# A change to a kernel

A Trainium2 kernel in Tile. Each change is traced through the code before it is run; then its result is given, and at the end why.

## The inputs

From the reference program:

~~~python
D_MODEL = 1024
BATCH = 1
SEQ = 1024
DEPTH = 2
CHUNK = 64
Q_BLOCK = 128
RMS_EPS = 1e-6
LN_EPS = 1e-5
ROPE_THETA = 500000.0
ROPE_FRACTION = 4
DIFF_HEADS = D_MODEL // 256
DIFF_HEAD_DIM = 64
DIFF_WIDTH = DIFF_HEADS * 2 * DIFF_HEAD_DIM
CONV_CHANNELS = D_MODEL - DIFF_WIDTH
CONV_WIDTH = 31
SSM_CHANNELS = D_MODEL // 4
SSM_GROUP = 16
SSM_GROUPS = SSM_CHANNELS // SSM_GROUP
SSM_STATE = 64
DT_MIN = 1e-3
DT_MAX = 1e-1
MLA_V_DIM = 128
MLA_HEADS = (D_MODEL - SSM_CHANNELS) // MLA_V_DIM
MLA_NOPE_DIM = 128
MLA_ROPE_DIM = 64
MLA_Q_RANK = D_MODEL // 4
MLA_KV_RANK = D_MODEL // 8
MLA_ROPE_THETA = 10000.0
D_FF = -(-8 * D_MODEL // (3 * 256)) * 256
EVEN_IN = 3 * DIFF_WIDTH + 2 * CONV_CHANNELS
ODD_IN = SSM_CHANNELS + MLA_Q_RANK + MLA_KV_RANK + MLA_ROPE_DIM
kernel_name = 'chunk_causal_hybrid_diffattn_conformer_s5_mla'
~~~

The reference program's inputs, by name, type and shape:

~~~text
x: float32 [1, 1024, 1024]
l0_mix_pre: float32 [1024]
l0_mix_post: float32 [1024]
l0_w_in: float32 [1024, 2560]
l0_lambda_q1: float32 [64]
l0_lambda_k1: float32 [64]
l0_lambda_q2: float32 [64]
l0_lambda_k2: float32 [64]
l0_subln: float32 [128]
l0_dw_w: float32 [31, 512]
l0_dw_b: float32 [512]
l0_conv_ln_g: float32 [512]
l0_conv_ln_b: float32 [512]
l0_w_out: float32 [1024, 1024]
l0_ffn_pre: float32 [1024]
l0_ffn_post: float32 [1024]
l0_w_gate: float32 [1024, 2816]
l0_w_up: float32 [1024, 2816]
l0_w_down: float32 [2816, 1024]
l1_mix_pre: float32 [1024]
l1_mix_post: float32 [1024]
l1_w_in: float32 [1024, 704]
l1_a_re: float32 [16, 64]
l1_a_im: float32 [16, 64]
l1_log_dt: float32 [16]
l1_b_re: float32 [16, 64, 16]
l1_b_im: float32 [16, 64, 16]
l1_c_re: float32 [16, 16, 64]
l1_c_im: float32 [16, 16, 64]
l1_d_skip: float32 [16, 16]
l1_w_glu: float32 [256, 256]
l1_b_glu: float32 [256]
l1_q_norm: float32 [256]
l1_w_uq: float32 [256, 1152]
l1_kv_norm: float32 [128]
l1_w_ukv: float32 [128, 1536]
l1_w_out: float32 [1024, 1024]
l1_ffn_pre: float32 [1024]
l1_ffn_post: float32 [1024]
l1_w_gate: float32 [1024, 2816]
l1_w_up: float32 [1024, 2816]
l1_w_down: float32 [2816, 1024]
~~~

## The kernel

This version passes the check below. Parts that the changes do not touch are left out, as marked.

~~~python
import math
from contextlib import ExitStack
import numpy as np
import concourse.bass as bass
import concourse.tile as tile
from concourse import mybir
from concourse.masks import make_identity
from concourse._compat import with_exitstack
F32 = mybir.dt.float32
F32R = mybir.dt.float32r
BF16 = mybir.dt.bfloat16
AF = mybir.ActivationFunctionType
# ... lines 13 to 16 left out
DRAM = bass.MemoryType.DRAM
P = 128
S = 1024
D = 1024
HALF = 512
NF = 22
ND = 8
RMS_EPS = 1e-6
LN_EPS = 1e-5
CW = 31
NEG = -1.0e30
MAGIC = 12582912.0
TWO_PI = (6.28125, 1.9350051879882812e-3, 3.0199159819898705e-7)
class Carve:
    def __init__(self, pool, n):
        self.bases = [pool.tile([P, 1024], F32, tag=t, name=f"carve{i}") for i, t in zip(range(n), ("wl", "wh", "raw", "wl"))]
        self.used = [0] * n
        self.tags = {}
    def tile(self, shape, dtype, tag, name, bufs=1):
        n = math.prod(shape[1:])
        if tag not in self.tags:
            cuts = []
            for _ in range(bufs):
                b = next(i for i, u in enumerate(self.used) if u + n <= 1024)
                cuts.append((b, self.used[b]))
                self.used[b] += n
            self.tags[tag] = [cuts, 0, n]
        rec = self.tags[tag]
        assert n <= rec[2]
        b, o = rec[0][rec[1] % len(rec[0])]
        rec[1] += 1
        t = self.bases[b][0:shape[0], o:o + n]
        if dtype != F32:
            t = t.bitcast(dtype)
        if len(shape) > 2:
            d = "abcd"[:len(shape) - 1]
            t = t.rearrange(f"p ({' '.join(d)}) -> p {' '.join(d)}", **{k: v for k, v in zip(d[1:], shape[2:])})
        return t
class Trunk:
    def __init__(self, ctx, tc, io):
        self.ctx, self.tc, self.nc, self.io = ctx, tc, tc.nc, io
        nc = self.nc
        self.const = ctx.enter_context(tc.tile_pool(name="const", bufs=1))
        self.wp = ctx.enter_context(tc.tile_pool(name="wp", bufs=5))
        self.yp = ctx.enter_context(tc.tile_pool(name="yp", bufs=2))
        self.pp = ctx.enter_context(tc.tile_pool(name="pp", bufs=2, space=PSUM))
        self.dr = ctx.enter_context(tc.tile_pool(name="dr", bufs=1, space=DRAM))
        c = self.const
        self.ident = c.tile([P, P], F32, name="ident")
        make_identity(nc, self.ident)
        self.ones = c.tile([P, P], F32, name="ones")
        nc.gpsimd.memset(self.ones, 1.0)
        self.mhalf = c.tile([P, 1], F32, name="mhalf")
        nc.gpsimd.memset(self.mhalf, -0.5)
        self.tmp = ctx.enter_context(tc.tile_pool(name="tmp", bufs=4))
        self.small = ctx.enter_context(tc.tile_pool(name="small", bufs=4))
        self.h1 = io["o_h1"] if "o_h1" in io else self.dr.tile([S, D], F32, name="h1")
        self.h2 = io["o_h2"] if "o_h2" in io else self.dr.tile([S, D], F32, name="h2")
        self.h3 = io["o_h3"] if "o_h3" in io else self.dr.tile([S, D], F32, name="h3")
        self.part = self.dr.tile([S, D], F32, name="part")
    def ob(self, name):
        self.flip = not getattr(self, "flip", False)
        return self.pp.tile([P, HALF], F32, tag="o" if self.flip else "f", name=name, bufs=1)
    def col(self, ap, n, name):
        t = self.const.tile([P, n], F32, name=name)
        self.nc.sync.dma_start(t, ap)
        return t
    def unit(self, src):
        nc = self.nc
        raw = self.wp.tile([P, 1024], F32, tag="raw", name="raw")
        nc.sync.dma_start(raw, src)
        hi = self.wp.tile([P, 1024], F32R, tag="wh", name="wh")
        nc.scalar.copy(hi, raw)
        lo = self.wp.tile([P, 1024], F32R, tag="wl", name="wl")
        nc.gpsimd.tensor_tensor(lo, raw, hi.bitcast(F32), op=ALU.subtract)
        return hi, lo
    def rstd(self, ss, n, eps):
        nc = self.nc
        r = self.small.tile([P, 1], F32, tag="rstd", name="rstd")
        nc.gpsimd.tensor_scalar(r, ss, 1.0 / n, eps, op0=ALU.mult, op1=ALU.add)
        nc.gpsimd.tensor_tensor(r, r, self.mhalf, op=ALU.pow)
        return r
    def sumsq(self, a):
        ss = self.small.tile([P, 1], F32, tag="ss", name="ss")
        junk = self.tmp.tile([P, D], BF16, tag="t", name="junk")
        if len(a.shape) == 3:
# ... lines 103 to 116 left out
    def x_tiles(self, xp, n=2):
        return [xp.tile([P, 4, 2, HALF], F32R, tag="x", name="xt") for _ in range(n)]
    def xs(self, X, d, lo=0, hi=HALF):
        t = X[d // 4]
        return t[:, d % 4, 0, lo:hi], t[:, d % 4, 1, lo:hi]
    def proj_cm(self, ps, W, X):
        wh, wl = W
        for d in range(ND):
            c = slice(d * P, (d + 1) * P)
            self.mm3(ps, (wh[:, c], wl[:, c]), self.xs(X, d), d == 0, d == ND - 1)
# ... lines 127 to 129 left out
    def first_norm(self, x, X, pool):
        nc = self.nc
        rows = []
        for tb in range(8):
            r = pool.tile([P, D], F32, tag="nt", name="nt", bufs=5)
            nc.sync.dma_start(r, x[tb * P:(tb + 1) * P, :])
            rows.append(r)
# ... lines 137 to 140 left out
        for tb, r in enumerate(rows):
# ... lines 142 to 146 left out
    def sandwich(self, acc, tb, res, hout, gpost, gpre, r, eng):
        nc = self.nc
        v3 = lambda t: t.rearrange("p (k c) -> p k c", k=2) if len(t.shape) == 2 else t
# ... lines 150 to 156 left out
        if gpre is not None:
            rs = self.sumsq(r)
            nc.vector.scalar_tensor_tensor(acc, r, rs, v3(gpre), op0=ALU.mult, op1=ALU.mult)
    def to_T(self, xn, X, b):
        nc = self.nc
        for q in range(2):
# ... lines 163 to 166 left out
            hi = X[q][:, :, 0, b * P:(b + 1) * P]
            nc.scalar.copy(hi, tr)
            nc.vector.tensor_tensor(X[q][:, :, 1, b * P:(b + 1) * P], tr, hi.bitcast(F32), op=ALU.subtract)
    def conv(self, X, first, pool):
# ... lines 171 to 173 left out
        Y = self.yp.tile([P, 4, S], F32, tag="y", name="yconv")
        for cc in range(4):
            wa, wg = first if cc == 0 else [self.unit(io["w_in0"][2 * cc + k]) for k in range(2)]
            cu = pool.tile([P, CW - 1 + S], F32, tag="cu", name="cu", bufs=2)
# ... lines 178 to 202 left out
    def conv_norm(self, Y, hf):
# ... lines 204 to 206 left out
        s1 = self.tmp.tile([P, HALF], F32, tag="t", name="s1")
# ... lines 208 to 212 left out
        s2 = self.tmp.tile([P, HALF], F32, tag="t", name="s2")
        for c in range(4):
# ... lines 215 to 218 left out
            else:
                sq = self.tmp.tile([P, HALF], F32, tag="t", name="sq")
                nc.scalar.activation(sq, y, AF.Square)
                nc.gpsimd.tensor_tensor(s2, s2, sq, op=ALU.add)
        yield
        r = self.rstd_a(s2, 512, LN_EPS)
        yield
# ... lines 226 to 231 left out
        yield
# ... lines 233 to 244 left out
    def rstd_b(self, r, tag="tr"):
# ... lines 246 to 249 left out
        rs = self.tmp.tile([P, HALF], F32, tag="t", name="rsb")
        nc.scalar.copy(rs, rb)
        return rs
    def rope_cm(self, ps, cos, sin, pool, eng):
        nc = self.nc
        raw = pool.tile([P, HALF], F32, tag="rr", name="rr", bufs=2)
        nc.scalar.copy(raw, ps)
        sw = pool.tile([P, HALF], F32, tag="rw", name="rw", bufs=1)
        nc.sync.dma_start(sw[0:64, :], raw[64:128, :])
        nc.sync.dma_start(sw[64:128, :], raw[0:64, :])
        eng.tensor_tensor(raw, raw, cos, op=ALU.mult)
        eng.tensor_tensor(sw, sw, sin, op=ALU.mult)
        eng.tensor_tensor(raw, raw, sw, op=ALU.add)
        return raw
    def qk0(self, X, Yc, pool):
        nc, io = self.nc, self.io
        cos = pool.tile([P, S], F32, tag="cos", name="cos", bufs=1)
        sin = pool.tile([P, S], F32, tag="sin", name="sin", bufs=1)
        nc.sync.dma_start(cos, io["rope0"][0])
        nc.sync.dma_start(sin, io["rope0"][1])
        self.qk_s = [self.dr.tile([HALF, 2, S], F32, name=f"{n}_s") for n in "qk"]
        self.v_s = self.dr.tile([S, 2, HALF], F32, name="v_s")
        for w, ch in ((0, 1), (0, 2), (1, 1), (1, 2), (0, 3), (1, 3), (0, 0), (1, 0)):
            W = self.unit(io["w_in0"][8 + 4 * w + ch])
# ... lines 274 to 284 left out
    def v0(self, X, Wv, sp):
        nc = self.nc
        for tb in range(8):
            ps = self.ob("psv")
            b = tb % 4
            for d in range(ND):
                wh, wl = Wv[d // 2]
                c = slice((d % 2) * HALF, (d % 2) * HALF + HALF)
                self.mm3(ps, self.xs(X[tb // 4], d, b * P, (b + 1) * P), (wh[:, c], wl[:, c]), d == 0, d == ND - 1)
            hi = sp.tile([P, HALF], F32R, tag="vh", name="vh", bufs=2)
            nc.scalar.copy(hi, ps)
            nc.sync.dma_start(self.v_s[tb * P:(tb + 1) * P, 0, :], hi.bitcast(F32))
            lo = sp.tile([P, HALF], F32R, tag="vl", name="vl", bufs=1)
            nc.vector.tensor_tensor(lo, ps, hi.bitcast(F32), op=ALU.subtract)
            nc.sync.dma_start(self.v_s[tb * P:(tb + 1) * P, 1, :], lo.bitcast(F32))
# ... lines 300 to 319 left out
    def banks(self, n):
        r = []
        for b in range(0, n, HALF):
            w = min(HALF, n - b)
            r.append((b, max(w, 256)))
        return r
    def pv(self, hf, Wt, offs, V, pool):
# ... lines 327 to 329 left out
        for i in range(ni):
            j0 = max(0, i - 4 * hf)
            lo = min(j0 * P, 256)
# ... lines 333 to 337 left out
            if j0 * P > lo:
                nc.gpsimd.memset(pt[:, :, lo:j0 * P].bitcast(F32), 0.0)
            nc.scalar.copy(pt[:, 0, v], tr[:, v])
            nc.vector.tensor_tensor(pt[:, 1, v], tr[:, v], pt[:, 0, v].bitcast(F32), op=ALU.subtract)
            self.mm3(o[:, lo:HALF], (V[0][:, i, :], V[1][:, i, :]), (pt[:, 0, lo:HALF], pt[:, 1, lo:HALF]), i == 0, i == ni - 1)
        return o
    def slots(self, n):
        ring = iter(range(10 ** 6))
        def take(name):
            k = next(ring) % n
            p = next(p for top, p in self.rings if k < top)
            return p.tile([P, S], F32R, tag=f"b{k}", name=name, bufs=1)
        return take
    def head0_qk(self, h, take):
# ... lines 352 to 354 left out
        for c in range(2 * h, 2 * h + 2):
            m, hi, lo = take("bm"), take("bh"), take("bl")
            for t, src in ((m, (k[c][0], k[c][1])), (hi, (q[c][0],) * 2), (lo, (q[c][1],) * 2)):
                nc.sync.dma_start(t[0:64, :].bitcast(F32), src[0])
                nc.sync.dma_start(t[64:128, :].bitcast(F32), src[1])
            M.append(m)
            Q.append((hi, lo))
        return Q, M
    def head0_v(self, h, take):
        V = []
        for k in range(2):
            t = take("bv").rearrange("p (b e) -> p b e", b=8)
            self.nc.sync.dma_start(t.bitcast(F32), self.v_s[:, k, h * P:(h + 1) * P].rearrange("(b p) e -> p b e", p=P))
            V.append(t)
        return V
    def attn0(self, first, v0, take, wpool, mid, units, fill):
# ... lines 371 to 373 left out
        for h in range(4):
            for hf in range(2):
                st = self.sm0(h, hf, *cur[:2], wpool)
                if h == 0 and hf == 1:
                    v0()
                    pool = mid()
                    Y = self.yp.tile([P, 4, S], F32, tag="y", name="yattn")
# ... lines 381 to 386 left out
                if prev is not None:
                    o = self.pv0(prev, pool)
                if last is not None:
                    self.post0(*last, Y)
                if o is not None:
                    post = self.post0a(prev, o)
                prev = (*st, cur)
# ... lines 394 to 400 left out
    def sm0(self, h, hf, Q, M, pool):
# ... lines 402 to 406 left out
        for jj in range(4):
# ... lines 408 to 411 left out
            p1 = pool.tile([P, S], F32, tag="p1", name="p1", bufs=2)
            for c in range(2):
                ps = self.pp.tile([P, S], F32, tag="big", name="pss")
# ... lines 415 to 422 left out
            offs.append(off)
            off += n
        return h, hf, Wt, offs, sums
    def pv0(self, st, pool):
        h, hf, Wt, offs, sums, V = st
# ... lines 428 to 431 left out
    def post0a(self, st, o):
        nc = self.nc
        sums = st[4]
        sq = self.tmp.tile([P, HALF], F32, tag="t", name="osq")
# ... lines 436 to 438 left out
        return st, o, self.rstd_a(sq, P, s0)
    def post0(self, st, o, r, Y):
        h, hf = st[0], st[1]
        rs = self.rstd_b(r)
        self.nc.vector.scalar_tensor_tensor(Y[:, h, hf * HALF:(hf + 1) * HALF], o, self.sub8, rs, op0=ALU.mult, op1=ALU.mult)
    def w_out(self, Y, units, tb, pool, psum, jb=2):
# ... lines 445 to 450 left out
        for c in range(2):
            cs = slice(c * HALF, (c + 1) * HALF)
            ps = psum("psw")
            for k in range(n):
                wh, wl = units[k]
                self.mm3(ps, (jt[:, k, 0, :], jt[:, k, 1, :]), (wh[:, cs], wl[:, cs]), k == 0, k == n - 1)
            yield cs, ps
# ... lines 458 to 464 left out
    def w_out_last(self, Y, src, res, hout, gpost, gpre, G, pool, fin=None):
# ... lines 466 to 468 left out
        for tb in range(8):
# ... lines 470 to 474 left out
            done.append(a)
            if tb == 0 and fin is not None:
                fin()
            if tb >= 2:
                G.to_T(done[tb - 2], tb - 2)
            if tb == 6:
                G.pre(0, 0)
        G.pre(0, 1)
        G.to_T(done[6], 6)
        G.pre(1, 0)
        G.to_T(done[7], 7)
        G.pre(1, 1)
# ... lines 487 to 515 left out
    def reduce_angle(self, r, x, k):
        v = self.nc.vector
        v.tensor_scalar(k, x, 1.0 / (2 * math.pi), MAGIC, op0=ALU.mult, op1=ALU.add)
# ... lines 519 to 530 left out
    def s5_prep(self, pool):
# ... lines 532 to 537 left out
        sm = lambda n, sh=(P, 8): pool.tile(list(sh), F32, tag="p_" + n, name=n, bufs=1)
        big = lambda n: pool.tile([P, 2, 9 * 16], F32, tag="pbig", name=n, bufs=3)
        lam = sm("lam", (P, 3, 8))
        nc.sync.dma_start(lam, io["s5_lam"])
        bm = sm("bm", (P, 2, 8, 16))
        nc.sync.dma_start(bm, io["s5_b"])
        dsk = sm("dsk", (32, 8))
        nc.sync.dma_start(dsk, io["s5_d"])
        eye = sm("eye", (32, 16))
        nc.sync.dma_start(eye, io["s5_eye"])
# ... lines 548 to 575 stand in the diff
        v.tensor_copy(o3(ai), pi[:, :, 1:2])
        v.tensor_tensor(den, lr, lr, op=ALU.mult)
# ... lines 578 to 595 stand in the diff
        px = lambda t, g, n: t[:, g, 0:n].rearrange("p g (s o) -> p g s o", o=1).to_broadcast([P, 2, n, 16])
        hx = lambda t, g, n: t[:, g].rearrange("p g (o h) -> p g o h", o=1).to_broadcast([P, 2, n, 16])
        bz = sm("bz", (P, 2, 8, 32))
        v.memset(bz, 0.0)
        for par in range(2):
            r = slice(par * 64, par * 64 + 64)
            v.tensor_copy(bz[r, :, :, par * 16:par * 16 + 16], bb[r])
        z = self.tmp.tile([P, 4, P], F32, tag="t", name="pz")
        nc.gpsimd.memset(z, 0.0)
        for ch in range(2):
            for par in range(2):
                nc.sync.dma_start(self.T_s[ch][:, :, par, :], z)
        for ch in range(2):
            K = pool.tile([32, 4, P], F32, tag="pK", name="K", bufs=2)
            for h in range(2):
                q2 = slice(2 * h, 2 * h + 2)
# ... lines 612 to 617 stand in the diff
                        nc.tensor.transpose(tr[:, q, ri, :], e[:, q, 0:P], self.ident)
                st = self.tmp.tile([P, 2, 2, P], F32, tag="t", name="pst")
                nc.scalar.copy(st, tr)
# ... lines 621 to 626 stand in the diff
                for q in range(2):
                    for ri, xx in enumerate((xr, xi)):
                        nc.tensor.matmul(kp[:, q, :], bz[:, ri, 4 * ch + 2 * h + q, :], xx[:, q, 0:P], start=ri == 0, stop=ri == 1)
                nc.scalar.copy(K[:, q2], kp)
            g = slice(4 * ch, 4 * ch + 4)
            de = sm("de", (32, 4, 16))
            v.tensor_tensor(de, dsk[:, g].rearrange("p (g o) -> p g o", o=1).to_broadcast([32, 4, 16]), eye.rearrange("p (o h) -> p o h", o=1).to_broadcast([32, 4, 16]), op=ALU.mult)
            v.tensor_tensor(K[:, :, 0:16], K[:, :, 0:16], de, op=ALU.add)
            for s in range(8):
                for par in range(2):
                    sg = 7 - s
# ... lines 638 to 643 stand in the diff
            for h in range(2):
                q2 = slice(2 * h, 2 * h + 2)
                g = slice(4 * ch + 2 * h, 4 * ch + 2 * h + 2)
                w = lambda n: pool.tile([P, 2, P], F32, tag="pbig", name=n, bufs=3)
# ... lines 648 to 658 stand in the diff
        self.z_s = [self.dr.tile([P, 8, P], F32, name=f"z{c}_s") for c in range(2)]
        for ch in (1, 0):
            tl = lambda n, sh, b=1: pool.tile(list(sh), F32, tag=n, name=n, bufs=b)
            UT = tl("UT", (P, 8, P))
            nc.sync.dma_start(UT, self.u_s[ch].rearrange("s (h g) c -> (s h) g c", g=8))
            E = tl("E", (P, 4, 2, P))
            nc.sync.dma_start(E, self.E_s[ch])
            ph = tl("ph", (P, 3, 4, P))
            nc.sync.dma_start(ph, self.ph_s[ch])
            T = tl("T", (P, 4, 2, P))
# ... lines 669 to 707 left out
                    for ri in range(2):
                        nc.tensor.matmul(Y[:, q, par, :], C[:, ri, q, :], Xm[ri][:, q, par, :], start=False, stop=ri == 1)
            z = tl("C", (P, 8, P))
            nc.scalar.activation(z, Y.rearrange("p q r c -> p (q r) c"), AF.Gelu_apprx_tanh)
            nc.sync.dma_start(self.z_s[ch], z)
    def s5_glu(self, Y):
        nc, io = self.nc, self.io
        W = self.unit(io["w_glu"])
        bg = self.col(io["b_glu"], 2, "bglu")
        zt = []
        for ch in range(2):
            z = self.wp.tile([P, S], F32, tag="raw", name="zt")
            nc.sync.dma_start(z.rearrange("p (t c) -> p t c", t=8), self.z_s[ch].rearrange("(t h) g c -> (h g) t c", h=16))
            hi = self.wp.tile([P, S], F32R, tag="wh", name="zh")
            nc.scalar.copy(hi, z)
            lo = self.wp.tile([P, S], F32R, tag="wl", name="zl")
            nc.vector.tensor_tensor(lo, z, hi.bitcast(F32), op=ALU.subtract)
            zt.append((z, (hi, lo)))
        for j in range(2):
            for hf in range(2):
                cs = slice(hf * HALF, (hf + 1) * HALF)
                ps = self.pp.tile([P, HALF], F32, tag="f", name="psgl", bufs=1)
                for i in range(2):
                    c = slice((2 * j + i) * P, (2 * j + i + 1) * P)
                    hl = zt[i][1]
                    self.mm3(ps, (W[0][:, c], W[1][:, c]), (hl[0][:, cs], hl[1][:, cs]), i == 0, i == 1)
                out = Y[:, j, :].rearrange("p (c t) -> p t c", t=8)[:, 4 * hf:4 * hf + 4, :]
                nc.vector.tensor_scalar(out, ps.rearrange("p (t c) -> p t c", c=P), bg[:, j:j + 1], None, op0=ALU.add)
        nc.scalar.activation(Y[:, 0:2, :], Y[:, 0:2, :], AF.Sigmoid)
# ... lines 737 to 739 left out
    def mla_in(self, X, pool, sp, accB, x2a):
        nc, io = self.nc, self.io
        tab = self.yp.tile([P, 4, S], F32, tag="y", name="ropetab")
# ... lines 743 to 746 left out
        self.q1_s = self.dr.tile([768, S], F32, name="q1_s")
        self.k1_s = self.dr.tile([768, S], F32, name="k1_s")
        self.r1_s = self.dr.tile([512, S], F32, name="r1_s")
        self.v1_s = self.dr.tile([S, 768], F32, name="v1_s")
# ... lines 751 to 768 left out
        def c_mm(hf, chs):
            raws, sq = [], None
            for ch in chs:
# ... lines 772 to 775 left out
                q = self.tmp.tile([P, HALF], F32, tag="t", name="csq")
                nc.scalar.activation(q, ps, AF.Square)
                if sq is not None:
                    nc.gpsimd.tensor_tensor(q, q, sq, op=ALU.add)
                raws.append(r)
                sq = q
            return raws, sq
        def c_norm(hf, chs, raws, r4):
            rs = self.rstd_b(r4)
            for ch, r in zip(chs, raws):
# ... lines 786 to 792 left out
        for hf in range(2):
# ... lines 794 to 814 left out
            if hf == 0:
                x2a.close()
    def mla_proj(self, pool, sp, take):
        nc, io = self.nc, self.io
        U = [self.unit(io["w_mla"][k]) for k in range(4)]
        def cm(ps, unit, off, chs, hf):
            for n, ch in enumerate(chs):
# ... lines 822 to 840 left out
        def direct(unit, off, chs):
            h, l = take("bh"), take("bl")
            for hf in range(2):
                ps, _ = wide("psp")
# ... lines 845 to 864 left out
        for h in range(6):
# ... lines 866 to 870 left out
            if h == 0:
                pass
# ... lines 873 to 882 left out
    def attn1(self, Y0, mr, first, take, pool, units, fill):
        nc = self.nc
        Y1 = self.yp.tile([P, 4, S], F32, tag="y", name="yattn1")
        rs = [self.r1_s[i * P:(i + 1) * P, :].rearrange("(d c) t -> c d t", c=2) for i in range(4)]
        def raw(srcs, eng):
            r = self.wp.tile([P, S], F32, tag="raw", name="rawb")
            for part, src in srcs:
                nc.sync.dma_start(part(r), src)
            hi, l = take("bh"), take("bl")
            nc.scalar.copy(hi, r)
            eng.tensor_tensor(l, r, hi.bitcast(F32), op=ALU.subtract)
            return hi, l
        dup = lambda src: [(lambda r: r[0:64, :], src), (lambda r: r[64:128, :], src)]
        full = lambda src: [(lambda r: r, src)]
        r = self.wp.tile([P, S], F32, tag="raw", name="rawk")
# ... lines 898 to 901 left out
        def head(h):
# ... lines 903 to 907 left out
            else:
                kh, kl = raw(full(self.k1_s[hs, :]), eng)
                qh, ql = raw(full(self.q1_s[hs, :]), eng)
            rh, rl = raw(dup(rs[h // 2][h % 2]), eng)
            if h > 0:
                V = raw([(blocks, self.v1_s[:, hs].rearrange("(b p) e -> p b e", p=P))], eng)
# ... lines 914 to 917 left out
        for h in range(6):
            cur = nxt
            for hf in range(2):
                st = self.sm1(h, hf, *cur, pool)
# ... lines 922 to 927 left out
                if prev is not None:
                    self.pv1(prev, Y0, Y1, pool)
                prev = st
# ... lines 931 to 933 left out
    def sm1(self, h, hf, ops, V, pool):
# ... lines 935 to 940 left out
        for jj in range(4):
# ... lines 942 to 946 left out
            ps = self.pp.tile([P, S], F32, tag="big", name="pss")
# ... lines 948 to 955 left out
            offs.append(off)
            off += n
        return h, hf, Wt, offs, V
    def pv1(self, st, Y0, Y1, pool):
        h, hf, Wt, offs, V = st
# ... lines 961 to 963 left out
class Ffn:
    def __init__(self, K, p, left, right):
        self.K, self.nc, self.left, self.right = K, K.nc, left, right
        self.gu, self.dn = K.io[p + "gu"], K.io[p + "dn"]
        self.h_s = K.dr.tile([7, NF // 2, P, HALF], F32, name=p + "h_s")
        self.xs = ExitStack()
        bx = self.xs.enter_context(left(p + "bx"))
        self.ev = self.xs.enter_context(left(p + "ev"))
        b = lambda n: bx.tile([P, 4, 2, HALF], F32R, tag="b", name=n, bufs=3)
        self.B = {(0, 0): b("B11"), (1, 0): b("B21"), (1, 1): b("B22")}
        self.bx = bx
# ... lines 975 to 980 stand in the diff
        bs = slice(b * P, (b + 1) * P)
        for q in range(2):
            tr = K.pp.tile([P, 4, P], F32, tag="tr", name="tr")
            for k in range(4):
                d = q * 4 + k
                nc.tensor.transpose(tr[:, k, :], xn[:, d * P:(d + 1) * P], K.ident)
            nc.scalar.copy((self.F1 if t else self.F0)[:, q, :, bs], tr)
            if (q, t) in self.B:
                B = self.B[q, t]
                hi = B[:, :, 0, bs]
                nc.scalar.copy(hi, tr)
                nc.vector.tensor_tensor(B[:, :, 1, bs], tr, hi.bitcast(F32), op=ALU.subtract)
        if t:
            f = lambda F, q: F[:, q, :, bs]
            for o, x, y in zip(((0, 0), (1, 0), (1, 1), (0, 1)), ((1, 0), (1, 1), (1, 1), (0, 1)), ((0, 0), (1, 0), (0, 0), (1, 1))):
# ... lines 996 to 998 left out
        nc, K = self.nc, self.K
# ... lines 1000 to 1005 left out
        self.T1 = split(K.yp.tile([P, 4, 2, HALF], F32R, tag="y", name="T1"), F0[:, 0], nc.vector)
        self.T2 = split(t("T2"), F1[:, 1], nc.vector)
        self.T3 = split(t("T3"), F1[:, 0], nc.gpsimd)
        self.T4 = split(self.bx.tile([P, 4, 2, HALF], F32R, tag="f", name="T4"), F0[:, 1], nc.gpsimd)
        self.E = F0.rearrange("p q (k d) c -> p (q k) d c", d=2)
    def raw(self, src, n=2):
        r = self.K.wp.tile([P, 2, HALF], F32, tag="raw", name="raw")
        if src is not None:
            self.nc.sync.dma_start(r[:, 0:n], src)
        return r
    def wsplit(self, r, n=2):
        K, nc = self.K, self.nc
        hi = K.wp.tile([P, 2, HALF], F32R, tag="wh", name="wh")
        nc.scalar.copy(hi[:, 0:n], r[:, 0:n])
        lo = K.wp.tile([P, 2, HALF], F32R, tag="wl", name="wl")
        nc.gpsimd.tensor_tensor(lo[:, 0:n], r[:, 0:n], hi[:, 0:n].bitcast(F32), op=ALU.subtract)
        return hi, lo
    def prod(self, ps, W, B):
        for c in range(2):
            for d in range(4):
                ds = slice(d * P, (d + 1) * P)
                self.K.mm3(ps[c], (W[0][:, c, ds], W[1][:, c, ds]), (B[:, d, 0, :], B[:, d, 1, :]), d == 0, d == 3)
    def big(self, n):
        t = self.K.pp.tile([P, 2, HALF], F32, tag="big", name=n)
        return t, [t[:, 0], t[:, 1]]
    def duo(self, tag, n):
        if tag == "o":
            return [self.K.ob(n) for _ in range(2)]
# ... lines 1034 to 1039 stand in the diff
            nc.sync.dma_start(self.h_s[blk, i], g)
    def pre(self, i, step):
        nc, K = self.nc, self.K
        A = self.raw(self.gu[i, step])
        W = self.wsplit(A)
        if step == 0:
            t, ps = self.big("b1")
            self.prod(ps, W, self.B[0, 0])
            self.p1[i] = self.ev.tile([P, 2, HALF], F32, tag="p1", name="p1", bufs=2)
            nc.scalar.copy(self.p1[i], t)
        else:
            ps = self.duo("o", "b2")
            self.prod(ps, W, self.B[1, 0])
            c = [K.tmp.tile([P, HALF], F32, tag="t", name="c11") for _ in range(2)]
            for k in range(2):
                nc.vector.tensor_tensor(c[k], self.p1[i][:, k], ps[k], op=ALU.add)
            self.emit(c[0], c[1], 0, i)
            self.c11[i] = c
        return A
    def pair(self, i):
        v = self.nc.vector
        full = i not in self.p1
        E = self.E
        add = lambda o, a, b: v.tensor_tensor(o, a, b, op=ALU.add)
# ... lines 1064 to 1069 stand in the diff
        p1 = self.p1.pop(i)
        A21, A22 = self.raw(self.gu[i, 2]), self.raw(self.gu[i, 3])
        S = self.raw(None)
        add(S, A21, A22)
        b5 = self.duo("tr", "b5")
        self.prod(b5, self.wsplit(S), self.T1)
        sub(S, S, A11)
        t, ps = self.big("b6")
        self.prod(ps, self.wsplit(S), self.T2)
# ... lines 1079 to 1082 left out
        sub(A12, A12, S)
        b3 = self.duo("o", "b3")
        self.prod(b3, self.wsplit(A12), self.B[1, 1])
# ... lines 1086 to 1092 left out
        self.prod(ps, self.wsplit(A21), self.T3)
# ... lines 1094 to 1096 left out
        store(c12[:, 1], c12[:, 0], u4[:, 0], ALU.add, 1)
        store(u4[:, 1], c12[:, 1], c11[0], ALU.subtract, 5)
        b4 = self.duo("tr", "b4")
        self.prod(b4, self.wsplit(A22), self.T4)
        for k in range(2):
            add(p1[:, k], p1[:, k], b4[k])
        both(p1, 2)
        store(p1[:, 1], p1[:, 0], u4[:, 1], ALU.subtract, 4)
    def up(self, mid=None):
        with self.right("tc") as tc:
# ... lines 1107 to 1114 stand in the diff
        add = lambda o, a, b: v.tensor_tensor(o, a, b, op=ALU.add)
        hs = ExitStack()
        hp = hs.enter_context(self.left("hp"))
        acc15 = ap.tile([P, 4, 2, HALF], F32, tag="a15", name="acc15")
        acc6 = ap.tile([P, 4, HALF], F32, tag="a6", name="acc6")
        acc23 = K.yp.tile([P, 4, 2, HALF], F32, tag="y", name="acc23")
        acc47 = K.yp.tile([P, 4, 2, HALF], F32, tag="y", name="acc47")
        a = {1: acc15[:, :, 0], 5: acc15[:, :, 1], 6: acc6, 2: acc23[:, :, 0], 3: acc23[:, :, 1], 4: acc47[:, :, 0], 7: acc47[:, :, 1]}
        half = lambda tag: hp.tile([P, 2, HALF], F32R, tag=tag, name=tag, bufs=3)
        spare = [half("hh"), half("hl")]
# ... lines 1125 to 1128 left out
        def hsplit(r, n):
            hi, lo = (spare.pop(0), spare.pop(0)) if spare else (half("hh"), half("hl"))
            nc.scalar.copy(hi[:, 0:n], r[:, 0:n])
            v.tensor_tensor(lo[:, 0:n], r[:, 0:n], hi[:, 0:n].bitcast(F32), op=ALU.subtract)
            return hi, lo
        def mm(ps, HW, tb, n):
            ts = slice(tb * P, (tb + 1) * P)
            for i, (H, W) in enumerate(HW):
                for g in range(n):
                    K.mm3(ps, (H[0][:, g, ts], H[1][:, g, ts]), (W[0][:, g], W[1][:, g]), i + g == 0, (i, g) == (len(HW) - 1, n - 1))
        def prod(k, H, W, n, first):
            for tp in range(2):
                ps = K.pp.tile([P, 2, HALF], F32, tag="big", name=f"psd{k}")
                for b in range(2):
                    mm(ps[:, b], [(H, W)], 2 * tp + b, n)
                dst = a[k][:, 2 * tp:2 * tp + 2]
                if first and tp == 0:
                    nc.scalar.copy(dst, ps)
                elif first:
                    v.tensor_copy(dst, ps)
                else:
                    add(dst, dst, ps)
        def tools(i, n):
# ... lines 1152 to 1154 left out
            wx = lambda x: self.wsplit(x, n)
            ld = lambda blk: self.raw(self.dn[blk, i:i + n].rearrange("g p c -> p g c"), n)
            return g, hx, wx, ld
# ... lines 1158 to 1161 left out
        def top(i, n, last):
            g, hx, wx, ld = tools(i, n)
            first = i == 0
            B11 = ld(0)
            prod(1, hx(0), wx(B11), n, first)
            if last:
                comb(nc.gpsimd, 2, 2, 1)
            B12, T = ld(1), self.raw(None)
            g(T, B12, B11)
            prod(5, hx(1), wx(T), n, first)
# ... lines 1172 to 1175 left out
            prod(6, hx(5), wx(T), n, first)
# ... lines 1177 to 1180 left out
            prod(2, hx(2), wx(B21), n, first)
            prod(3, hx(4), wx(B22), n, first)
            return B12, B21, B22, T
        def low(i, n, B):
            g, hx, wx, ld = tools(i, n)
            B12, B21, B22, T = B
            g(B12, B22, B12)
            prod(7, hx(6), wx(B12), n, i == 0)
            g(B21, B21, T)
            prod(4, hx(3), wx(B21), n, i == 0)
# ... lines 1191 to 1195 left out
        if mid is not None:
            mid()
        B = top(i2, n, True)
        free = [t[:, 2 * j:2 * j + 2] for t in (a[1], a[5], a[6], a[1]) for j in range(2)]
        end(0, acc23, free[0:2], 0)
        g, hx2, wx, ld = tools(i2, n)
        _, hx1, _, ld1 = tools(i1, n)
        B12, B21, B22, T = B
        g(B12, B22, B12)
        HW7 = [(hx2(6), wx(B12))]
# ... lines 1206 to 1212 left out
        HW7.append((hx1(6), wx(C12)))
# ... lines 1214 to 1220 left out
        HW4 = [(hx2(3), wx(B21))]
# ... lines 1222 to 1224 left out
        HW4.append((hx1(3), wx(C21)))
        for tb in range(4):
            ps = K.pp.tile([P, HALF], F32, tag="big", name="ps4")
            mm(ps, HW4, tb, n)
            add(a[4][:, tb], a[4][:, tb], ps)
        hs.close()
        end(1, acc47, free[4:8], 0)
@with_exitstack
def trunk_kernel(ctx, tc, io, upto="all"):
    K = Trunk(ctx, tc, io)
    nc = tc.nc
    right = lambda name, bufs=1: tc.tile_pool(name=name, bufs=bufs, side="right", reuse_waits="tile")
    left = lambda name, bufs=1: tc.tile_pool(name=name, bufs=bufs, side="left", reuse_waits="tile")
    wo = [io["l0_w_out"][k * P:(k + 1) * P, :] for k in range(8)]
    ring, xst = ctx.enter_context(ExitStack()), ctx.enter_context(ExitStack())
    xp = xst.enter_context(left("x1", 3))
    X = [[*K.x_tiles(xp, 1), K.yp.tile([P, 4, 2, HALF], F32R, tag="y", name="xt")], K.x_tiles(xp)]
    with right("t1") as t1:
        first = K.first_norm(io["x"], X, t1)
        K.lam(t1)
    t2s = xst.enter_context(left("t2s"))
    with right("t2") as t2:
        Yc = K.conv(X, first, t2)
        K.qk0(X, Yc, t2)
    norms = [K.conv_norm(Yc, hf) for hf in range(2)]
    for _ in range(3):
        for n in norms:
            next(n)
    Wv = [K.unit(io["w_in0"][16 + u]) for u in range(4)]
    K.rings = [(6, ring.enter_context(right("ringa")))]
    take = K.slots(14)
    qk = K.head0_qk(0, take)
    t3a = ring.enter_context(right("t3a"))
    late, units = [], []
    def mid():
        xst.close()
        K.rings.append((14, ring.enter_context(right("ringb"))))
        late.append(ring.enter_context(right("t3b")))
        return ring.enter_context(right("t3", 2))
    Ya = K.attn0(qk, lambda: K.v0(X, Wv, t2s), take, t3a, mid, lambda: units.extend(K.unit(s) for s in wo[4:8]), lambda: [K.w_out_first(Yc, units, i, late[0]) for i in range(8)])
    ring.close()
    G = Ffn(K, "l0_", left, right)
    with right("t4") as t4:
        gpost = K.bcast(t4, io["l0_mix_post"], "gpost")
        gpre = K.bcast(t4, io["l0_ffn_pre"], "gpre")
        K.w_out_last(Ya, wo[0:4], io["x"], K.h1, gpost, gpre, G, t4)
    if upto == "mix0":
        G.xs.close()
        return K
    G.up(lambda: K.s5_prep(Carve(K.wp, 4)))
    x2, x2a, fn = ExitStack(), ExitStack(), ExitStack()
    X1, st = [], {}
    f0 = fn.enter_context(right("f0n"))
    def end0(hf, acc, res, b0):
        row = lambda b: acc[:, b].rearrange("p k c -> p (k c)")
        if hf == 0 and b0 == 0:
            st["g"] = K.bcast(f0, io["l0_ffn_post"], "gpost"), K.bcast(f0, io["l1_mix_pre"], "gpre")
        if hf == 1:
            xb = K.x_tiles(x2.enter_context(left("x2b", 2)))
            X1.extend((K.x_tiles(x2a.enter_context(left("x2a", 2))), xb))
            for b in range(4):
                K.to_T(st[0](b), X1[0], b)
        for b, r in enumerate(res, b0):
            K.sandwich(row(b), 4 * hf + b, K.h1, K.h2, *st["g"], r, nc.vector)
        st[hf] = row
    def prep():
        with left("pp5") as p5:
            K.s5_prep(p5)
    G.down(end0, f0)
    fn.close()
    if upto == "ffn0":
        x2a.close()
        x2.close()
        return K
    wo = [io["l1_w_out"][k * P:(k + 1) * P, :] for k in range(8)]
    with right("t5") as t5:
        with right("t5s") as t5s:
            K.mla_in(X1, t5, t5s, st[1], x2a)
            Y0 = K.yp.tile([P, 4, S], F32, tag="y", name="ymix1")
            x2.close()
            ring = ctx.enter_context(ExitStack())
            K.rings = [(6, ring.enter_context(left("ringc")))]
            take = K.slots(16)
            mr = K.rings[0][1].tile([P, S], F32R, name="mr")
            with right("s5") as s5:
                K.s5_main(s5)
                qkv = K.mla_proj(t5, t5s, take)
    t6 = ring.enter_context(left("t6", 2))
    K.rings.append((8, ring.enter_context(left("ringd"))))
    K.rings.append((16, ring.enter_context(right("ringe"))))
    t6b = ring.enter_context(right("t6b"))
    units = []
    Y1 = K.attn1(Y0, mr, qkv, take, t6, lambda: units.extend(K.unit(s) for s in wo[0:4]), lambda: [K.w_out_first(Y0, units, i, t6b) for i in range(8)])
    ring.close()
    G = Ffn(K, "l1_", left, right)
    with right("t7") as t7:
        gpost = K.bcast(t7, io["l1_mix_post"], "gpost")
        gpre = K.bcast(t7, io["l1_ffn_pre"], "gpre")
        K.w_out_last(Y1, wo[4:8], K.h2, K.h3, gpost, gpre, G, t7)
    if upto == "mix1":
        G.xs.close()
        return K
    G.up()
    with right("f1n") as f1:
        g1 = []
        def end1(hf, acc, res, b0):
            if not g1:
                g1.append(K.bcast(f1, io["l1_ffn_post"], "gpost"))
            for b, r in enumerate(res, b0):
                K.sandwich(acc[:, b].rearrange("p k c -> p (k c)"), 4 * hf + b, K.h3, io["o_out"], g1[0], None, r, nc.vector if hf else nc.gpsimd)
        G.down(end1, f1)
    return K
def _rope(n, theta):
    inv = (np.float32(theta) ** (-np.arange(0, n, 2, dtype=np.float32) / np.float32(n))).astype(np.float32)
    ang = np.arange(S, dtype=np.float32)[:, None] * inv[None, :]
    return np.cos(ang).T.astype(np.float32), np.sin(ang).T.astype(np.float32)
def _stat(w):
    n = w.shape[1] // P
    return np.ascontiguousarray(w.reshape(w.shape[0] // P, P, n, P).transpose(2, 1, 0, 3).reshape(n, P, w.shape[0]))
def _layout(inputs):
    a = {k: np.ascontiguousarray(v) for k, v in inputs.items()}
    io = {"x": a["x"].reshape(S, D)}
    w = a["l0_w_in"]
# ... lines 1348 to 1379 left out
    io["s5_eye"] = np.concatenate([np.eye(16, dtype=np.float32)] * 2)
# ... lines 1381 to 1393 left out
def kernel(**inputs):
# ... lines 1395 to 1398 left out
    for name, a in _layout(inputs).items():
        arrays[f"in_{name}_dram"] = a
        io[name] = nc.dram_tensor(f"in_{name}_dram", a.shape, mybir.dt.from_np(a.dtype), kind="ExternalInput").ap()
    io["o_out"] = nc.dram_tensor("out_0_dram", (1, S, D), F32, kind="ExternalOutput").ap().rearrange("o s d -> (o s) d")
# ... lines 1403 to 1406 left out
~~~

## The check

Each version is built for the chip and then run in the instruction-level simulator with its race detector on. The run must end, and the outputs must be finite and agree with the reference within bounds. A version can fail by a data race, a semaphore race, a deadlock, NaN or inf, wrong values, a read of memory that it has not written, or a refusal by the build. The simulator fills memory that was never written with NaN and refuses most reads of bytes that still belong to an earlier tile. Tile gives a tile its slot at its first write; tiles of one tag take their slots in the order in which the code first writes them, while other ready work may be reordered; a deadlock over slots is found when the kernel is built.

## Change 1, to the kernel above

~~~diff
--- before.py
+++ after.py
@@ -548,28 +548,34 @@
         lr, li = lam[:, 0, :], lam[:, 1, :]
         dt = sm("dt")
         v.tensor_copy(dt, self.exp_acc(lam[:, 2, :], pool, "xd"))
+        yield
         x = sm("x")
         v.tensor_tensor(x, lr, dt, op=ALU.mult)
         mag = sm("mag")
         v.tensor_copy(mag, self.exp_acc(x, pool, "xm"))
+        yield
         rho = sm("rho")
         v.tensor_scalar(x, x, 8.0, None, op0=ALU.mult)
         v.tensor_copy(rho, self.exp_acc(x, pool, "xr"))
+        yield
         th, k = sm("th"), sm("k")
         v.tensor_tensor(x, li, dt, op=ALU.mult)
         self.reduce_angle(th, x, k)
+        yield
         cs, sn = sm("cs"), sm("sn")
         self.sincos(cs, sn, th)
         pr, pi = sm("pr", (P, 8, 9)), sm("pi", (P, 8, 9))
         tp = sm("tp", (P, 8, 4))
         v.memset(pr[:, :, 0:1], 1.0)
         v.memset(pi[:, :, 0:1], 0.0)
+        yield
         o3 = lambda t: t.rearrange("p (g o) -> p g o", o=1)
         v.tensor_tensor(pr[:, :, 1:2], o3(mag), o3(cs), op=ALU.mult)
         v.tensor_tensor(pi[:, :, 1:2], o3(mag), o3(sn), op=ALU.mult)
         for w in (1, 2, 4):
             sl, bc = slice(1, 1 + w), lambda t: t[:, :, w:w + 1].to_broadcast([P, 8, w])
             self.cmul(pr[:, :, 1 + w:1 + 2 * w], pi[:, :, 1 + w:1 + 2 * w], pr[:, :, sl], pi[:, :, sl], bc(pr), bc(pi), tp[:, :, 0:w])
+            yield
         nr, den, fr, fi = sm("nr"), sm("den"), sm("fr"), sm("fi")
         ai = sm("ai")
         v.tensor_scalar(o3(nr), pr[:, :, 1:2], -1.0, None, op0=ALU.add)
@@ -578,18 +584,21 @@
         v.tensor_tensor(k, li, li, op=ALU.mult)
         v.tensor_tensor(den, den, k, op=ALU.add)
         v.reciprocal(den, den)
+        yield
         v.tensor_tensor(fr, nr, lr, op=ALU.mult)
         v.tensor_tensor(k, ai, li, op=ALU.mult)
         v.tensor_tensor(fr, fr, k, op=ALU.add)
         v.tensor_tensor(fr, fr, den, op=ALU.mult)
         v.tensor_tensor(fi, ai, lr, op=ALU.mult)
         v.tensor_tensor(k, nr, li, op=ALU.mult)
+        yield
         v.tensor_tensor(fi, fi, k, op=ALU.subtract)
         v.tensor_tensor(fi, fi, den, op=ALU.mult)
         bb = sm("bb", (P, 2, 8, 16))
         tb = sm("tb", (P, 8, 16))
         b16 = lambda t: o3(t).to_broadcast([P, 8, 16])
         self.cmul(bb[:, 0], bb[:, 1], b16(fr), b16(fi), bm[:, 0], bm[:, 1], tb)
+        yield
         cm = sm("bm", (P, 2, 8, 16))
         nc.sync.dma_start(cm, io["s5_c"])
         vw = lambda t, n: t[:, :, 0:n * 16].rearrange("p g (s h) -> p g s h", h=16)
@@ -612,6 +621,7 @@
                 g = slice(4 * ch + 2 * h, 4 * ch + 2 * h + 2)
                 er, ei, et = big("er"), big("ei"), big("et")
                 self.cmul(vw(er, 8), vw(ei, 8), px(pr, g, 8), px(pi, g, 8), hx(bb[:, 0], g, 8), hx(bb[:, 1], g, 8), vw(et, 8))
+                yield
                 tr = self.pp.tile([P, 2, 2, P], F32, tag="tr", name="trE")
                 for ri, e in enumerate((er, ei)):
                     for q in range(2):
@@ -621,6 +631,7 @@
                 nc.sync.dma_start(self.E_s[ch][:, q2], st)
                 xr, xi, xt = big("xr"), big("xi"), big("xt")
                 self.cmul(vw(xr, 9), vw(xi, 9), px(pr, g, 9), px(pi, g, 9), hx(cm[:, 0], g, 9), hx(cm[:, 1], g, 9), vw(xt, 9), neg_im=True)
+                yield
                 for ri, xx in enumerate((xr, xi)):
                     nc.sync.dma_start(self.C_s[ch][:, ri, q2], xx[:, :, 16:16 + P])
                 kp = self.pp.tile([32, 2, P], F32, tag="tr", name="kp")
@@ -638,6 +649,7 @@
                     nc.sync.dma_start(self.T_s[ch][sg * 16:sg * 16 + 16, :, par, s * 16:P], K[par * 16:par * 16 + 16, :, 0:P - s * 16])
         v.tensor_scalar(x, th, 8.0, None, op0=ALU.mult)
         self.reduce_angle(th, x, k)
+        yield
         it = sm("tb", (P, P))
         nc.gpsimd.iota(it, pattern=[[1, P]], base=0, channel_multiplier=0, allow_small_or_imprecise_dtypes=True)
         for ch in range(2):
@@ -648,11 +660,13 @@
                 an, kk, co = w("an"), w("kk"), w("co")
                 v.tensor_tensor(an, o3(th)[:, g].to_broadcast([P, 2, P]), it.rearrange("p (o c) -> p o c", o=1).to_broadcast([P, 2, P]), op=ALU.mult)
                 self.reduce_angle(an, an, kk)
+                yield
                 self.sincos(co, kk, an)
                 nc.sync.dma_start(self.ph_s[ch][:, 0, q2], co)
                 nc.sync.dma_start(self.ph_s[ch][:, 1, q2], kk)
                 v.tensor_copy(an, o3(rho)[:, g].to_broadcast([P, 2, P]))
                 v.memset(an[:, :, 0:1], 0.0)
+                yield
                 nc.sync.dma_start(self.ph_s[ch][:, 2, q2], an)
     def s5_main(self, pool):
         nc, v = self.nc, self.nc.vector
@@ -975,6 +989,7 @@
         self.F1 = bx.tile([P, 2, 4, HALF], F32, tag="f", name="F1")
         self.F0 = K.yp.tile([P, 2, 4, HALF], F32, tag="y", name="F0")
         self.p1, self.c11 = {}, {}
+        self.side = iter(())
     def to_T(self, xn, tb):
         K, nc = self.K, self.nc
         t, b = tb // 4, tb % 4
@@ -1034,6 +1049,7 @@
         return [self.K.pp.tile([P, HALF], F32, tag=tag, name=n) for _ in range(2)]
     def emit(self, g, u, blk, i):
         nc = self.nc
+        next(self.side, None)
         nc.scalar.activation(g, g, AF.Silu)
         nc.vector.tensor_tensor(g, g, u, op=ALU.mult)
         if blk is not None:
@@ -1064,6 +1080,7 @@
         sub = lambda o, a, b: v.tensor_tensor(o, a, b, op=ALU.subtract)
         both = lambda c, blk: self.emit(c[:, 0], c[:, 1], blk, i)
         def store(o, x, y, op, blk):
+            next(self.side, None)
             self.nc.gpsimd.tensor_tensor(o, x, y, op=op)
             self.nc.sync.dma_start(self.h_s[blk, i], o)
         A11, A12 = [self.pre(i, k) if full else self.raw(self.gu[i, k]) for k in range(2)]
@@ -1107,8 +1124,10 @@
             self.x_sums(tc)
             for i in range(NF // 2):
                 if i == 2 and mid is not None:
-                    mid()
+                    self.side = mid()
                 self.pair(i)
+            for _ in self.side:
+                pass
         self.xs.close()
     def down(self, end, ap, mid=None):
         nc, K, v = self.nc, self.K, self.nc.vector
~~~

### Trace

1. Hunks, in order.
 - `s5_prep`, hunks 1 to 5: bare `yield`s make it a generator. Counted: after `dt`, `mag`, `rho`, `reduce_angle`, the memsets (5), three in the `w` loop (8), after `reciprocal` (9), after the `k` product (10), after `bb` (11). Then two per (ch, h), after the `er` and `xr` cmuls (19), one after the second angle reduction (20), and two per (ch, h) in the phase loop (28).
 - `Ffn.__init__`: `self.side = iter(())`.
 - `emit` and `store`: `next(self.side, None)` first.
 - `up`: `self.side = mid()` at i == 2, and a drain after the loop.
 Storage touched: the four `Carve` bases in pool `wp` (tags wl, wh, raw, wl; bufs=5), `tmp` tag t, PSUM tag tr, and the DRAM scratch E_s, C_s, T_s, ph_s.

2. Does the generator start and finish? `mid` is `lambda: K.s5_prep(Carve(K.wp, 4))`; the Carve argument is built at the call, and the body starts at the first `next`. `for _ in self.side: pass` runs whatever is left. `emit` calls made by `pre` inside `w_out_last` come before i == 2 and meet the empty iterator from `__init__`. The second `Ffn` gets `G.up()` without `mid`, so its `side` stays empty. `prep()` with `p5` would now create an unstarted generator, but the printed call is `G.down(end0, f0)`, which does not pass it. Closed: every segment is emitted, in order.

3. Are values read before they are written? Segments keep their program order, and `s5_main`, the reader of E_s and ph_s, is called long after `up` returns. The dependencies between segments are on the same tiles as before. Closed by the drain line.

4. Which bases does Carve really fill, and when? Floats per partition, by first use:
 - lam 24, bm 256, dsk 8, eye 16: 304 in base 0.
 - dt, x, mag, rho, th, k, cs, sn: 64, giving 368. pr and pi 144, tp 32: 544. nr, den, fr, fi, ai 40: 584. bb 256: 840. tb 128: 968. The `exp_acc` temporaries are left out and can only add to this.
 - bz is 512; 968 + 512 exceeds 1024, so it goes to base 1 (tag wh).
 - pbig is 2*144 = 288, three buffers: the first at base 2 (tag raw) offset 512 (to 800), behind a `pK` buffer. 800 + 288 = 1088 does not fit, so the second and third go to base 3 (tag wl) at 0 and 288.
 - pK is 512, two buffers, carved before `pbig`: the first fits base 1 at 512 (512 + 512 = 1024), and the second goes to base 2 at 0.
 Thus the raw base is in use. Its first write is the `er, ei, et` cmul of the segment ending at yield 12. Its last uses are the `an` tiles, also tag pbig, up to `nc.sync.dma_start(self.ph_s[ch][:, 2, q2], an)` after yield 28. Base 2 therefore holds one of the five raw slots from segment 12 to the end of the generator.

5. Over which pairs does that stretch? Printed calls of `next` per pair from i = 2: `emit` in `pre` step 1, `store` to block 1, `store` to block 5, `both(p1, 2)`, `store` to block 4, so at least five. A few more can stand in the left-out lines, as `h_s` has seven blocks and blocks 3 and 6 have no printed writer. With about seven per pair, segment 12 falls in pair 3 and segment 29 in pair 6. Even at five, segment 12 falls in pair 4 and the end in pair 7. About sixteen calls separate the first use from the last, more than one pair, so at least one complete pair start lies between.

6. How many raw slots does one pair need at once? The trip after segment 12:
 `A11, A12 = [self.pre(i, k) if full else ...]` takes two, since `pre` ends with `return A`.
 `A21, A22 = self.raw(self.gu[i, 2]), self.raw(self.gu[i, 3])` takes two more.
 `S = self.raw(None)` takes a fifth at its first write, `add(S, A21, A22)`.
 Can any of the four have been released by then? A11 is read by `sub(S, S, A11)`, A12 by `sub(A12, A12, S)`, A21 by `self.wsplit(A21)`, A22 by `self.wsplit(A22)`. All four reads follow S's write, and the first two need S's value. So five live raw tiles are required. `wp` has `bufs=5`, and Carve keeps one. Four remain, and S cannot get a slot before the Carve raw base is released.

7. Could the scheduler simply run the rest of `s5_prep` first and free that base? Take the case where E/K work remains after this S. Segments 13 on write `trE` and `kp` in PSUM tag tr. The pair's `b5 = self.duo("tr", "b5")` stands earlier in the code, and tiles of one tag are first written in code order. `b5` is first written by `self.prod(b5, self.wsplit(S), self.T1)`, which needs S. So the later `trE` waits for `b5`, `b5` for S, S for the raw base, and the base for its last pbig access, which lies behind that `trE`. That is a cycle.
 At seven calls a pair, two calls fill segments 11 and 12 counted from pair 2 at 1: pair 2 does 1 to 7, pair 3 does 8 to 14, and pair 4's S comes at about segment 15, while E/K segments run to 20. The cycle holds. At five a pair, segment 12 is the second call of pair 4, whose calls are 11 to 15, and pair 5's S precedes segment 16 or 17. At eight, pair 3 does 9 to 16 and pair 4's S precedes 17 or 18. The `trE` of the fourth (ch, h) is in segment 19, so it is still ahead in each case.

8. Did the previous version avoid this? There `mid()` emitted the whole of `s5_prep` before pair 2's own allocations, so nothing of pair 2 stood between the first and last pbig use. Base 2 was released without needing any later raw tile, and pair 2 then found five slots.

9. Remaining places. Tag wl loses two slots (bases 0 and 3) and wh one (base 1); `wsplit` takes one of each per product, and these are released by the matmuls, so three and four suffice. Tag t has four slots: `c` from `pre` holds two while `pz` and `pst` come and go within prep segments; these have no cyclic need visible in the printed lines. No new operand on any engine appears; the instructions themselves are the same.

10. Weighing. Values, races and space show no fault. The raw tag's demand of six live tiles against five slots, with the tr ordering closing the cycle, is certain on any schedule, since S's need and the Carve hold are data dependencies. It is met when slots are assigned at build time, before any simulation. The forecast is a deadlock over slots of `wp` tag raw, around pair 4 of the layer-0 `up`.

Verdict before the run: it deadlocks (chance of passing: 4 in 100).

### Result

The version deadlocked.

~~~text
DeadlockException: Deadlock detected!
Tile raw_5972 (needed by I-5973, InstTensorTensor from kernel.py::1079) is waiting for a slot of tag 'raw' (without tag= or offset=, a tile's tag is its name) of pool 'wp' (bufs=5); all of that tag's slots are held by carve2_5171, raw_5882, raw_5915, raw_5968, raw_5970.
If the tiles on a line above must be live at the same time, raise bufs= for their tag or give some of them another tag.
  line 1422, in kernel: with tile.TileContext(nc, schedule_with_timeline_sim=True) as tc:
~~~

## Trying a fix

Steps 4 and 6 found it: carve2_5171 is base 2, raw_5882, raw_5915, raw_5968 and raw_5970 are A11, A12, A21 and A22, and raw_5972 is S, written at line 1079. Base 2 must leave tag raw; tag wh has room for it.

~~~diff
--- before.py
+++ after.py
@@ -30,5 +30,5 @@
 class Carve:
     def __init__(self, pool, n):
-        self.bases = [pool.tile([P, 1024], F32, tag=t, name=f"carve{i}") for i, t in zip(range(n), ("wl", "wh", "raw", "wl"))]
+        self.bases = [pool.tile([P, 1024], F32, tag=t, name=f"carve{i}") for i, t in zip(range(n), ("wl", "wh", "wh", "wl"))]
         self.used = [0] * n
         self.tags = {}
~~~

All five raw slots return to the pair, so S no longer waits for the preparation. Tags wl and wh each keep three of five slots; printed pair products need one of each at a time, and their matmuls release them without later preparation work. All slots are 4 KiB, so space is unchanged. The remaining risk is a hidden cycle through tags tr and t in left-out pair lines, which seems small. Chance of passing: 82 in 100.

The patched version passed the check.

The run confirms that the interleaved preparation builds and passes once its base leaves tag `raw`; the patched version was not run on a chip. This cures the fault and adds no dependency line. It gives up one `wh` slot during the preparation. "Base 2 must leave tag raw" is too strong: the rule on slots would also allow a larger `bufs` for `raw`, untried here. That the hidden risk "seems small" was a guess at left-out lines.

## Why change 1 failed

The rule, which the message itself gives, is that tiles live together need as many slots of their tag. The earlier passing kernel had the same demand, but `mid()` emitted the whole preparation before pair 2 took its tiles, so the borrowed slot could be released without any of them.

On a chip. The build stops while the instructions are being ordered, so no program exists and nothing reaches a chip.

The trace in hindsight. Step 6 decided it by counting the live `raw` tiles beside the Carve base, and step 7 supplied why the base stays held.

Step 1 is false in "hunks 1 to 5": six hunks lie in `s5_prep`. Its later totals (yield 12, 20 and 28) recount correctly, as do step 4's offsets 968 and 800 from the printed lines.

Step 4 is right on the last use of base 2. The 24 `big` tiles before the phase loop are a multiple of three, so by its layout `an` always takes the first `pbig` buffer, in base 2, and `kk` and `co` lie in base 3. The last access is therefore the `an` store after yield 28, in step 5's segment 29, which at seven calls a pair is in pair 6. The span covers more than one pair.

Step 5's calls per pair, and so "pair 4" in steps 7 and 10, rest partly on left-out lines; the message names no pair. Step 9's claim that three `wl` slots suffice was open when the build stopped on `raw`. The patched version passed with three slots left in each of `wl` and `wh`, which bears it out. No second fault appeared.

To carry over. When a block that borrows pool slots is changed from one burst into a generator interleaved with a loop, count the tiles of each borrowed tag that one loop trip keeps live, add the borrowed slots, and compare with `bufs`. Then check whether the borrowed slot's last use waits on a tile that the trip writes first.
